# A change to a kernel

A Trainium2 kernel in raw Bass. Each change is traced through the code before it is run; then its result is given, and at the end why.

## The inputs

From the reference program:

~~~python
D_MODEL = 1024
BATCH = 1
SEQ = 2048
DEPTH = 1
GRID_W = 64
CTX_LEN = 256
RET_HEAD_DIM = 128
RET_WIDTH = D_MODEL // 2
RET_HEADS = RET_WIDTH // RET_HEAD_DIM
RET_CHUNK = 128
RET_EPS = 1e-5
ROPE_BASE = 10000.0
RWKV_HEAD_DIM = 64
RWKV_WIDTH = D_MODEL // 2
RWKV_HEADS = RWKV_WIDTH // RWKV_HEAD_DIM
DECAY_LORA = 64
ICLR_LORA = 64
GATE_LORA = 128
RWKV_EPS = 64e-5
N_EXPERTS = 16
EXPERT_FF = 1024
CAPACITY_FACTOR = 2
N_MOD = 6
NORM_EPS = 1e-6
STATE_SIZES = (RET_WIDTH, RET_WIDTH, RWKV_WIDTH, RWKV_WIDTH, DECAY_LORA, ICLR_LORA)
QUERY_SIZES = (RET_WIDTH, RET_WIDTH, RWKV_WIDTH, GATE_LORA, 2 * D_MODEL)
STATE_COLS = sum(STATE_SIZES)
IN_COLS = STATE_COLS + sum(QUERY_SIZES)
SHIFT_STATE_COLS = 2 * RWKV_WIDTH + DECAY_LORA + ICLR_LORA
SHIFT_QUERY_COLS = RWKV_WIDTH + GATE_LORA
SHIFT_COLS = SHIFT_STATE_COLS + SHIFT_QUERY_COLS
kernel_name = 'hybrid_retention_rwkv7_ecmoe_dit_layer'
_drawn_inputs = setup_inputs
def setup_inputs(seed: int = 0) -> dict:
    key = jax.random.key(seed)
    ks = iter(jax.random.split(key, 32))
    f32 = jnp.float32
    def nrm(shape, scale):
        return scale * jax.random.normal(next(ks), shape, f32)
    L, D = DEPTH, D_MODEL
    ret_init = jnp.log(-jnp.log1p(-(2.0 ** (-5.0 - jnp.arange(RET_HEADS, dtype=f32)))))
    return {
        'x': nrm((BATCH, SEQ, D), 1.0),
        'c': nrm((BATCH, D), 1.0),
        'ctx': nrm((BATCH, CTX_LEN, D), 1.0),
        'c_ctx': nrm((D,), 1.0),
        'w_mod': nrm((L, D, N_MOD * D), 0.5 * D ** -0.5),
        'b_mod': nrm((L, N_MOD * D), 0.02),
        'norm_g': 1.0 + nrm((L, 4, D), 0.05),
        'w_in': nrm((L, D, IN_COLS), D ** -0.5),
        'ret_log_decay': ret_init[None, None, :] + nrm((L, 2, RET_HEADS), 0.1),
        'ret_gn_g': 1.0 + nrm((L, RET_WIDTH), 0.05),
        'rwkv_mu': jax.random.uniform(next(ks), (L, 2, SHIFT_COLS), f32, 0.0, 0.5),
        'rwkv_k_k': 0.85 + nrm((L, RWKV_WIDTH), 0.05),
        'rwkv_k_a': 1.0 + nrm((L, RWKV_WIDTH), 0.05),
        'rwkv_r_k': nrm((L, RWKV_WIDTH), 0.1),
        'rwkv_w0': jax.random.uniform(next(ks), (L, 2, RWKV_WIDTH), f32, -6.0, 0.0),
        'rwkv_w2': nrm((L, 2, DECAY_LORA, RWKV_WIDTH), 0.5 * DECAY_LORA ** -0.5),
        'rwkv_a0': nrm((L, 2, RWKV_WIDTH), 0.1),
        'rwkv_a2': nrm((L, 2, ICLR_LORA, RWKV_WIDTH), ICLR_LORA ** -0.5),
        'rwkv_g2': nrm((L, GATE_LORA, RWKV_WIDTH), GATE_LORA ** -0.5),
        'rwkv_ln_g': 1.0 + nrm((L, RWKV_WIDTH), 0.05),
        'rwkv_ln_b': nrm((L, RWKV_WIDTH), 0.02),
        'w_br_ret': nrm((L, RET_WIDTH, D), RET_WIDTH ** -0.5),
        'w_br_rwkv': nrm((L, RWKV_WIDTH, D), RWKV_WIDTH ** -0.5),
        'w_out': nrm((L, D, D), D ** -0.5),
        'w_router': nrm((L, D, N_EXPERTS), D ** -0.5),
        'w_gate': nrm((L, N_EXPERTS, D, EXPERT_FF), D ** -0.5),
        'w_up': nrm((L, N_EXPERTS, D, EXPERT_FF), D ** -0.5),
        'w_down': nrm((L, N_EXPERTS, EXPERT_FF, D), EXPERT_FF ** -0.5),
    }
def setup_inputs(seed=0):
    import zlib
    import numpy as np
    out = dict(_drawn_inputs(seed))
    spreads = {}
    factors = {'rwkv_ln_b': 7.867, 'rwkv_a0': 3.592, 'rwkv_w2': 2.667}
    for name, (base, spread) in spreads.items():
        noise = np.random.default_rng([zlib.crc32(name.encode()), seed]).standard_normal(out[name].shape)
        drawn = base * np.exp(spread * noise) if base else spread * noise
        out[name] = jnp.asarray(drawn.astype(out[name].dtype))
    for name, factor in factors.items():
        out[name] = (out[name] * factor).astype(out[name].dtype)
    return out
~~~

## The kernel

This version passes the check below. Parts that the changes do not touch are left out, as marked.

~~~python
from contextlib import ExitStack
import numpy as np
import concourse.bass as bass
from concourse import mybir
F32 = mybir.dt.float32
F32R = mybir.dt.float32r
BF16 = mybir.dt.bfloat16
I32 = mybir.dt.int32
U32 = mybir.dt.uint32
ALU = mybir.AluOpType
ACT = mybir.ActivationFunctionType
AX = mybir.AxisListType
# ... lines 13 to 17 left out
NT = TOK // P
# ... lines 19 to 21 left out
HALF = 512
# ... lines 23 to 29 left out
Z_RK, Z_RV, Z_K, Z_V, Z_WA, Z_GD, Z_RQ, Z_R, Z_RG, Z_MG = 0, 4, 8, 12, 16, 17, 18, 22, 26, 30
# ... lines 31 to 97 left out
def rwkv_chunks(nc, T, hold):
    C, HC, NG, GH, LEV, B = P, 64, 2, 4, 5, 4
    SLABS = 2 * NT
    LAST = SLABS - 1
    with Room(nc, "rwc") as room:
# ... lines 103 to 143 left out
        exists = lambda j: 0 <= j < SLABS
        const_in, scan_in, low_ok, zero_ok, copy_ok = [sem(n) for n in ("const_in", "scan_in", "low_ok", "zero_ok", "copy_ok")]
        lds, lws, low_in = [[sem(f"{n}{d}") for d in range(2)] for n in ("lds", "lws", "low_in")]
        N = dict(um=1, am=1, m1=2, trm=3, bonm=1, t0m=2, xm=2 * LEV, tm=2 * LEV, ttm=LEV, em=2, gm=6, rhm0=1, rhm1=1, uum0=1, uum1=1, ym0=1, ym1=1, sm0=1, sm1=1,
                 m1d=4, xb0=2, tt0=2, xd=2 * LEV, ed=2, erc=2, gd=6, hadd0=1, hadd1=1, hup0=1, hup1=1,
                 scan=1, kd1=1, dd=1, kd2=1, dd2=1, bd=1, fld=1, dld=1, betad=1, kappad=1,
                 atb=2, tbc=2 * LEV, ttc=LEV - 1, t32=2, tt32=1, sgu=1, asg=1, eal=1, erho=1, ebk=1, fex=1, trc=3, bonc=1,
                 rhc0=1, rhc1=1, uc0=1, uc1=1, yc0=1, yc1=1, al=1, rho=1, bonp=1, imt=2, tth=1)
        S = {n: sem(n) for n in N}
# ... lines 153 to 156 left out
        def at(name, j, k=None):
            return N[name] * j + (N[name] if k is None else k) + START
# ... lines 159 to 162 left out
        def _(sp):
# ... lines 164 to 198 left out
            for h in range(SLABS + 3):
                if h + 2 < SLABS:
                    for n in ("am", "kd1", "kd2", "bd", "al", "rho", "bonp", "trm"):
                        sp.wait_ge(S[n], at(n, h))
                    load(h + 2)
                if h < SLABS:
# ... lines 205 to 209 left out
                if h == SLABS - 6:
# ... lines 211 to 216 left out
                    with nc.allow_non_contiguous_dma("decays of a head pair over the halves of the partitions, channel parameters over partitions"):
# ... lines 218 to 223 left out
            for t in range(2):
                sp.wait_ge(y_out[t], 16 * SLABS + START)
            sp.wait_ge(b_out, 16 * SLABS + START)
        @block.gpsimd
        def _(gp):
# ... lines 229 to 241 left out
            def bonus(j):
                gp.wait_ge(lds[j % 2], 16 * NLD * (j // 2 + 1) + START)
                gp.wait_ge(S["kd2"], at("kd2", j))
# ... lines 245 to 270 left out
            for h in range(SLABS):
# ... lines 272 to 279 left out
        def _(act):
            cp = lambda out, in_, n: act.activation(out, in_, ACT.Copy).then_inc(S[n], 1)
            def decays(j):
                act.wait_ge(S["um"], at("um", j))
                if j:
                    act.wait_ge(S["dd2"], at("dd2", j - 1))
                act.activation(sg[:, :, :], f4(PB[1]), ACT.Sigmoid).then_inc(S["sgu"], 1)
# ... lines 287 to 309 left out
            def carry(j):
                act.wait_ge(S["fld"], at("fld", j))
                if j >= B:
                    act.wait_ge(S["hup0"], at("hup0", j - B))
                act.activation(F[j % B][:, :, :, :], fl[:, :, :, None].to_broadcast([P, 2, 4, WD]), ACT.Exp, scale=-DEC).then_inc(S["fex"], 1)
            def coupling(j, g):
                act.wait_ge(S["m1d"], at("m1d", j, 2 * g + 2))
                if j:
                    act.wait_ge(S["xm"], at("xm", j - 1))
                cp(ATb[:, g, :, :], BK[j % B][:, GH * g:GH * g + GH, 0, :], "atb")
            def turned(j, k):
                act.wait_ge(S["trm"], at("trm", j, k + 1))
                if j >= B:
                    act.wait_ge(S["sm1"], at("sm1", j - B))
                dst, src = ((v_t, TTP), (beta_t, XB[0]), (kappa_t, XB[1]))[k]
                cp(dst[j % B][:, :], src[:, :], "trc")
            def bonus(j):
                act.wait_ge(S["bonm"], at("bonm", j))
                if j:
                    act.wait_ge(b_out, 16 * j + START)
                cp(bo[:, :], XB[0][:, 0:C], "bonc")
            def copies(l, j):
                for g in range(NG):
                    if l:
                        act.wait_ge(S["tm"], at("tm", j, 2 * (l - 1) + g + 1))
                    else:
                        act.wait_ge(S["t0m"], at("t0m", j, g + 1))
                    cp(Tb[:, g, :, :], h4(TP[g]), "tbc")
                if l:
                    act.wait_ge(S["ttm"], at("ttm", j, l))
                    cp(TTb[:, :, :, :].rearrange("p g h c -> p (g h c)"), TTP[:, :], "ttc")
            def right_side(j, t):
                z = side(turn_of(j, t))
                act.wait_ge(S[f"rhm{t}"], at(f"rhm{t}", j))
                cp(R[t][z, :], PB[t][z, :], f"rhc{t}")
            def solved(j, t):
                z = side(turn_of(j, t))
                act.wait_ge(S[f"uum{t}"], at(f"uum{t}", j))
                cp(U[t][z, :], PB[t][z, :], f"uc{t}")
            def outputs(j, t):
                z = side(1 - turn_of(j, t))
                act.wait_ge(S[f"ym{t}"], at(f"ym{t}", j))
                if j:
                    act.wait_ge(y_out[t], 16 * j + START)
                cp(yo[t][z, :], PB[t][z, :], f"yc{t}")
            def inverses(j):
                for g in range(NG):
                    act.wait_ge(S["tm"], at("tm", j, 2 * LEV - 1 + g))
                    if j:
                        act.wait_ge(S["em"], at("em", j - 1, g + 1))
                        act.wait_ge(S["imt"], at("imt", j - 1, g + 1))
                    cp(T32[:, g, :, :], h4(TP[g]), "t32")
                act.wait_ge(S["ttm"], at("ttm", j))
                if j:
                    act.wait_ge(S["gd"], at("gd", j - 1))
                    act.wait_ge(S["tth"], at("tth", j - 1))
                cp(TT32[:, :, :, :].rearrange("p g h c -> p (g h c)"), TTP[:, :], "tt32")
            decays(0)
            learning(0)
            scale_bk(0)
            scale_al(0)
            scale_rho(0)
            carry(0)
            act.wait_ge(const_in, 16 * NCONST + START)
            act.activation(ident2b[:, :], ident2[:, :], ACT.Copy).then_inc(copy_ok, 1)
            act.activation(firstb[:, :, :], first[:, :, :], ACT.Copy).then_inc(copy_ok, 1)
            for g in range(NG):
                coupling(0, g)
            for k in range(3):
                turned(0, k)
            decays(1)
            learning(1)
            bonus(0)
            copies(0, 0)
            for h in range(SLABS + 2):
                n, inverting, prepare = h + 1, h < SLABS, h + 1 < SLABS
                if exists(h - 2):
                    right_side(h - 2, 1)
                if inverting:
                    copies(1, h)
                if exists(h - 2):
                    solved(h - 2, 1)
                if prepare:
                    scale_bk(n)
                if inverting:
# ... lines 395 to 400 stand in the diff
                    copies(3, h)
                if prepare:
                    scale_rho(n)
                if exists(h - 2):
                    outputs(h - 2, 1)
                if exists(h - 1):
# ... lines 407 to 425 stand in the diff
                if h + 2 < SLABS:
                    learning(h + 2)
                if prepare:
                    bonus(n)
        @block.vector
        def _(ve):
            tt = ve.tensor_tensor
            def running(j):
                ve.wait_ge(S["sgu"], at("sgu", j))
                if j:
                    ve.wait_ge(S["dld"], at("dld", j - 1))
                ve.tensor_tensor_scan(L[:, :, :].rearrange("p q t -> p (q t)"), scanm[:, :, :].rearrange("p q t -> p (q t)"),
                                      sg[:, :, :].rearrange("p q t -> p (q t)"), 0.0, ALU.mult, ALU.add).then_inc(S["scan"], 1)
            def key1(j):
                ve.wait_ge(lds[j % 2], 16 * NLD * (j // 2 + 1) + START)
                ve.wait_ge(S["asg"], at("asg", j))
                if j:
                    ve.wait_ge(S["bonp"], at("bonp", j - 1))
                ve.scalar_tensor_tensor(kd[:, :, :], av[:, :, :], -1.0, ld[j % 2]["kka"][:, :, :], ALU.add, ALU.mult).then_inc(S["kd1"], 1)
            def centred(j):
                ve.wait_ge(S["scan"], at("scan", j))
                if j:
                    for n in ("ebk", "eal", "erho"):
                        ve.wait_ge(S[n], at(n, j - 1))
                tt(halves(D), halves(L), halves(L)[:, :, :, 31:32].to_broadcast([P, 4, 2, HC]), ALU.subtract).then_inc(S["dd"], 1)
            def key2(j):
                ve.wait_ge(S["kd1"], at("kd1", j))
                tt(kd[:, :, :], kd[:, :, :], ld[j % 2]["kS"][:, :, :], ALU.add).then_inc(S["kd2"], 1)
            def exclusive(j):
                ve.wait_ge(S["dd"], at("dd", j))
                tt(D2[:, :, :], D[:, :, :], sg[:, :, :], ALU.subtract).then_inc(S["dd2"], 1)
            def removal(j):
                ve.scalar_tensor_tensor(bb[:, :, :], av[:, :, :], -1.0, ld[j % 2]["kkn"][:, :, :], ALU.mult, ALU.mult).then_inc(S["bd"], 1)
            def carried(j):
                d = j % 2
                upto, after = halves(L)[:, :, :, 31], halves(D)[:, :, :, HC - 1]
                enter, leave = (upto, after) if d == 0 else (after, upto)
                s, o = turn_of(j, 0), turn_of(j, 1)
                if j:
                    ve.wait_ge(S["fex"], at("fex", j - 1))
                if j >= 2:
                    ve.wait_ge(S["dld"], at("dld", j - 2))
                tt(fl[:, 0, :], enter[:, :, s], dl[d][:, :], ALU.add)
                tt(fl[:, 1, :], enter[:, :, o], leave[:, :, s], ALU.add).then_inc(S["fld"], 1)
                ve.wait_ge(S["fld"], at("fld", j))
                ve.tensor_copy(dl[d][:, :], leave[:, :, o]).then_inc(S["dld"], 1)
            def scaled(j):
                ve.wait_ge(S["ebk"], at("ebk", j))
                ve.wait_ge(S["bd"], at("bd", j))
                if j:
                    ve.wait_ge(S["trm"], at("trm", j - 1))
                tt(beta[:, :, :], bb[:, :, :], e_bk[:, :, :], ALU.mult).then_inc(S["betad"], 1)
                tt(kappa[:, :, :], kd[:, :, :], e_bk[:, :, :], ALU.mult).then_inc(S["kappad"], 1)
            def masked(j, z):
                ve.wait_ge(S["m1"], at("m1", j, z + 1))
                if j >= B:
                    ve.wait_ge(S["ym1"], at("ym1", j - B))
                for o in range(2):
                    tt(BK[j % B][:, GH * z + o:GH * z + o + 3:2, :, :].rearrange("p q k c -> p q (k c)"),
                       MB[z][o][:, :].rearrange("p (q m) -> p q m", q=2),
                       quad[:, j % 2, :, :].rearrange("p k c -> p (k c)")[:, None, :].to_broadcast([P, 2, 4 * HC]), ALU.mult).then_inc(S["m1d"], 1)
            def seeds(j, g):
                ve.wait_ge(S["atb"], at("atb", j, g + 1))
                if j:
                    ve.wait_ge(S["ttm"], at("ttm", j - 1))
                tt(Xb[:, g, :, :], ATb[:, g, :, :], firstb[:, j % 2, None, :].to_broadcast([P, GH, HC]), ALU.mult).then_inc(S["xb0"], 1)
                ve.wait_ge(S["xb0"], at("xb0", j, g + 1))
                tt(TTb[:, g, :, :], Xb[:, g, :, :], ident2b[:, None, :].to_broadcast([P, GH, HC]), ALU.add).then_inc(S["tt0"], 1)
            def levels(l, j):
                for g in range(NG):
                    ve.wait_ge(S["xm"], at("xm", j, 2 * l + g + 1))
                    tt(Xb[:, g, :, :], h4(XB[g]), level[:, j % 2, l, None, :].to_broadcast([P, GH, HC]), ALU.mult).then_inc(S["xd"], 1)
            def errors(j, g):
                ve.wait_ge(S["em"], at("em", j, g + 1))
                ve.wait_ge(S["imt"], at("imt", j, g + 1))
                tt(Er[:, g, :, :], h4(RB[g]), ImT[:, g, :, :], ALU.add).then_inc(S["ed"], 1)
            def rounded_error(j, g):
                ve.wait_ge(S["ed"], at("ed", j, g + 1))
                ve.tensor_copy(ErH[:, g, :, :], Er[:, g, :, :]).then_inc(S["erc"], 1)
            def refine(r, j, g):
                ve.wait_ge(S["gm"], at("gm", j, 2 * r + g + 1))
                tt(Gr[j % 2][:, g, :, :], h4(RB[g]), TT32[:, g, :, :], ALU.add).then_inc(S["gd"], 1)
            def state(j, t):
                d = j % 2
                u, k = (j, 1) if t == 0 else (j + 2, 0)
                ve.wait_ge(S[f"sm{t}"], at(f"sm{t}", j))
                hb = Hb[d][:, :, :, :]
                for o in range(2):
                    r = side(o)
                    ins = tt(H[d][r, :, :], EB[r, 0:256].rearrange("p (q c) -> p q c", q=4), hb[r, :, o, :], ALU.add)
                ins.then_inc(S[f"hadd{t}"], 1)
                ve.wait_ge(S["fex"], at("fex", u))
                ve.wait_ge(S[f"hadd{t}"], at(f"hadd{t}", j))
                for o in range(2):
                    r = side(o)
                    ins = tt(Hb[d][r, :, o, :], H[d][r, :, :], F[u % B][r, k, :, :], ALU.mult)
                ins.then_inc(S[f"hup{t}"], 1)
            ve.wait_ge(scan_in, 16 + START)
            running(0)
            for part in (key1, centred, key2, exclusive, removal):
                part(0)
            ve.wait_ge(zero_ok, 1 + START)
            carried(0)
            scaled(0)
            ve.wait_ge(const_in, 16 * NCONST + START)
            ve.wait_ge(copy_ok, 2 + START)
            for z in range(2):
                masked(0, z)
            for g in range(NG):
                seeds(0, g)
            running(1)
            for h in range(SLABS + 2):
                n, inverting, prepare = h + 1, h < SLABS, h + 1 < SLABS
                if inverting:
                    levels(0, h)
                if exists(h - 1):
                    refine(1, h - 1, 0)
                    refine(1, h - 1, 1)
                if prepare:
                    centred(n)
                if inverting:
# ... lines 547 to 557 stand in the diff
                    key2(n)
                if exists(h - 2) and exists(h):
                    state(h - 2, 1)
# ... lines 561 to 569 stand in the diff
                    masked(n, 0)
                if exists(h - 1):
                    state(h - 1, 0)
                if prepare:
                    masked(n, 1)
                    for g in range(NG):
                        seeds(n, g)
                if inverting:
                    for g in range(NG):
                        errors(h, g)
                        rounded_error(h, g)
                    refine(0, h, 0)
                    refine(0, h, 1)
                if h + 2 < SLABS:
                    running(h + 2)
        @block.tensor
        def _(pe):
            mm = pe.matmul
            def decays(j):
                d = j % 2
                pe.wait_ge(lws[d], 32 * (j // 2 + 1) + START)
                if j:
                    pe.wait_ge(S["asg"], at("asg", j - 1))
                if j >= 4:
                    pe.wait_ge(S["yc1"], at("yc1", j - 4))
                for q in range(4):
                    m = mm(f4(PB[1])[:, q, :], w2[:, d, q * P:q * P + P], wS[d][:, :], start=True, stop=True)
                m.then_inc(S["um"], 1)
            def learning(j):
                d = j % 2
                pe.wait_ge(S["sgu"], at("sgu", j))
                for q in range(4):
                    m = mm(f4(PB[1])[:, q, :], a2[:, d, q * P:q * P + P], aS[d][:, :], start=True, stop=True)
                m.then_inc(S["am"], 1)
            def pairs(j, z):
                u = j % B
                if z == 0:
                    for n in ("betad", "kappad", "al", "rho"):
                        pe.wait_ge(S[n], at(n, j))
                    if j:
                        pe.wait_ge(S["xd"], at("xd", j - 1))
                elif j:
                    pe.wait_ge(S["t32"], at("t32", j - 1))
                for q in (2 * z, 2 * z + 1):
                    for k, src in enumerate((beta, kappa)):
                        for o in range(2):
                            for s in range(2):
                                r, c = side(o), (256 * (q % 2) + 128 * k)
                                m = mm(MB[z][o][side(s), c:c + 128].rearrange("p (a c) -> p a c", a=2), src[r, q, side(s)],
                                       AR[u][r, q, :, side(s)], start=True, stop=True)
                m.then_inc(S["m1"], 1)
            def turn(j, k):
                if k == 0:
                    pe.wait_ge(lds[j % 2], 16 * NLD * (j // 2 + 1) + START)
                    if j:
                        pe.wait_ge(S["tt32"], at("tt32", j - 1))
                else:
                    pe.wait_ge(S["m1d"], at("m1d", j, k))
                dst, src = ((TTP, ld[j % 2]["vS"]), (XB[0], beta), (XB[1], kappa))[k]
                for q in range(4):
                    m = pe.transpose(f4(dst)[:, q, :], src[:, q, :], ident[:, :])
                m.then_inc(S["trm"], 1)
            def bonus(j):
                pe.wait_ge(S["trc"], at("trc", j, 2))
                pe.wait_ge(S["bonp"], at("bonp", j))
                for q in range(4):
                    m = mm(XB[0][32 * q:32 * q + 32, 0:C], ones32[:, :], bon[:, q, :], start=True, stop=True, skip_group_check=True)
                m.then_inc(S["bonm"], 1)
            def inverse_seed(j):
                pe.wait_ge(S["m1d"], at("m1d", j))
                pe.wait_ge(S["trc"], at("trc", j, 1))
                for g in range(NG):
                    pe.wait_ge(S["tt0"], at("tt0", j, g + 1))
                    for h in range(GH):
                        for z in map(side, range(2)):
                            mm(h4(TP[g])[z, h, :], TTb[z, g, h, :], ident2b[z, :], start=(h == 0), stop=False, skip_group_check=True)
                    for z in map(side, range(2)):
                        m = mm(TTP[z, 256 * g:256 * g + 256], ident2b[z, :], TTb[z, g, :, :].rearrange("p h c -> p (h c)"),
                               start=(g == 0), stop=False, skip_group_check=True)
                    m.then_inc(S["t0m"], 1)
# ... lines 650 to 749 left out
            decays(0)
# ... lines 751 to 760 left out
            decays(1)
# ... lines 762 to 764 left out
            for h in range(SLABS + 2):
                p, n, inverting, prepare = h - 1, h + 1, h < SLABS, h + 1 < SLABS
# ... lines 767 to 805 left out
                if h + 2 < SLABS:
                    decays(h + 2)
                if inverting:
                    double(4, h)
                if prepare:
# ... lines 811 to 813 left out
                if prepare:
# ... lines 815 to 818 left out
                if prepare:
# ... lines 820 to 823 left out
                if prepare:
# ... lines 825 to 827 left out
                if h + 2 < SLABS:
# ... lines 829 to 831 left out
                if prepare:
                    bonus(n)
def rwkv_mix(nc, T, hold, carry):
# ... lines 835 to 840 left out
    with Room(nc, "mix") as room:
        sb, sem = room.sb, room.sem
        ident, ln, eps = hold["ident"], carry["ln"], sb("eps", [P, 1])
        spread = carry["spread"]
        y = [carry["y0"]] + [sb(f"y{u}", [P, 2, HALF]) for u in range(1, B)]
# ... lines 846 to 852 left out
        raw = [carry["yr"], sb("yw", [P, 4, W])]
# ... lines 854 to 859 left out
        y_in = [carry["y_in"]] + [sem(f"y_in{u}") for u in range(1, B)]
        rows_in = [sem(f"rows_in{u}") for u in range(B)]
        w_in, gate_in, raw_in = carry["w_in"], [sem(f"gate_in{u}") for u in range(NG)], carry["raw_in"]
# ... lines 863 to 1096 left out
        def _(act):
# ... lines 1098 to 1111 left out
            def weighted(t):
                u = t % 2
                act.wait_ge(y_turned, t + 1 + START)
                if t == 0:
                    act.wait_ge(carry["const_in"], 48)
# ... lines 1117 to 1174 left out
        def _(pe):
            def spread_bonus(t):
                if t == 0:
                    pe.wait_ge(carry["const_in"], 48)
# ... lines 1179 to 1252 left out
def mixer_output(nc, T, top, hold):
    NL, NW = LAT // P, 6
    with Room(nc, "mxo") as room:
# ... lines 1256 to 1279 left out
        (turned, h_ok, parted, ev_ok, logged, mx_ok, sub_ok, ex_ok, den_ok, rden_ok, af_ok, ar_ok, a_turned, a_ok) = [sem(n) for n in (
            "turned", "h_ok", "parted", "ev_ok", "logged", "mx_ok", "sub_ok", "ex_ok", "den_ok", "rden_ok", "af_ok", "ar_ok", "a_turned", "a_ok")]
# ... lines 1282 to 1337 left out
        def _(act):
# ... lines 1339 to 1350 left out
            def moved(n):
                act.wait_ge(turned, n + 1 + START)
# ... lines 1353 to 1391 left out
        def _(ve):
# ... lines 1393 to 1405 left out
            for n in range(NL):
# ... lines 1407 to 1423 left out
                if n >= 2:
                    ve.wait_ge(xh_out[u], 16 * (n // 2) + START)
                    ve.wait_ge(turned, n - 1 + START)
# ... lines 1427 to 1442 left out
        def _(pe):
# ... lines 1444 to 1461 left out
            def turn(n):
# ... lines 1463 to 1467 left out
                t.then_inc(turned, 1)
# ... lines 1469 to 1503 left out
def choose(nc, T, top, first):
# ... lines 1505 to 1508 left out
    A, bits, ident, same, before, blocks, lanes, rep, slots = [top[n] for n in (
        "A", "bits", "ident", "same", "before", "blocks", "lanes", "rep", "slots")]
    raw, wh, wl, xg, offs, zero = [first[n] for n in ("raw", "wh", "wl", "xg", "offs", "zero")]
    with Room(nc, "cho") as room:
# ... lines 1513 to 1531 left out
        (cand_ok, cnt_ok, tot_ok, kept_ok, t_ok, step, summed, turned, hot_ok, found, placed, owned, zero_ok) = [sem(n) for n in (
            "cand_ok", "cnt_ok", "tot_ok", "kept_ok", "t_ok", "step", "summed", "turned", "hot_ok", "found", "placed", "owned", "zero_ok")]
# ... lines 1534 to 1560 left out
        def _(ve):
# ... lines 1562 to 1617 left out
            ve.wait_ge(turned, 1 + START)
# ... lines 1619 to 1648 left out
        def _(pe):
# ... lines 1650 to 1664 left out
            m.then_inc(turned, 1)
# ... lines 1666 to 1677 left out
def experts(nc, T, top, first):
# ... lines 1679 to 1682 left out
    with Room(nc, "exp", start=START) as room:
# ... lines 1684 to 1695 left out
        (made, made0, turned, x_hi, x_lo, silu_ok, hid_ok, h_turned, h_hi, h_lo, rows_ok, row0_ok,
         spent, spent_v) = [sem(n) for n in ("made", "made0", "turned",
# ... lines 1698 to 1735 left out
        def _(gp):
# ... lines 1737 to 1743 left out
            def body(u, i, n):
                gp.wait_ge(turned, n * 2 + 2 + START)
# ... lines 1746 to 1773 left out
        def _(pe):
            def turn(t, n):
# ... lines 1776 to 1779 left out
                m.then_inc(turned, 1)
# ... lines 1781 to 1796 left out
            m.then_inc(turned, 1)
# ... lines 1798 to 1827 left out
        def _(act):
            def move(t, n, src=tp):
                act.wait_ge(turned, n * 2 + (t + 1) + START)
# ... lines 1831 to 1996 left out
def project(nc, T, ident, pick, rowmod, scale, biasT, cond, weights, tokens, channels, modulation):
# ... lines 1998 to 2001 left out
    S = len(ORDER)
# ... lines 2003 to 2032 left out
    with Room(nc, "fro", start=0) as room:
# ... lines 2034 to 2064 left out
        (const_ok, keep_ok, sums, root, recips, scaled, turned, hv_a, hv_v, hi_done, lo_done, mod_made, mod_moved, mod_added,
         late_ok, late_t, late_r, late_out, zeroed, zero_out) = [sem(n) for n in (
            "const_ok", "keep_ok", "sums", "root", "recips", "scaled", "turned", "hv_a", "hv_v", "hi_done", "lo_done", "mod_made", "mod_moved",
# ... lines 2068 to 2076 left out
        def _(sp):
            def rows_in(n):
                sp.wait_ge(turned, n - 2)
# ... lines 2080 to 2154 left out
                        gp.dma_start(tiled[kind + "S"][p, :, at:at + end - j0], y).then_inc(y_out[i % 4], 16)
# ... lines 2156 to 2187 left out
        def _(act):
# ... lines 2189 to 2199 left out
            def apply(n):
                r = int(n < CT)
                act.wait_ge(turned, n + 1)
# ... lines 2203 to 2309 left out
        def _(pe):
            def turn(n):
# ... lines 2312 to 2317 left out
                t.then_inc(turned, 1)
# ... lines 2319 to 2389 left out
        def _(ve):
# ... lines 2391 to 2396 left out
            def apply(n):
                r = int(n < CT)
                ve.wait_ge(turned, n + 1)
# ... lines 2400 to 2503 left out
def retention(nc, T, hold, carry):
# ... lines 2505 to 2508 left out
    with Room(nc, "ret") as room:
# ... lines 2510 to 2549 left out
        def _(sp):
# ... lines 2551 to 2584 left out
            for n in range(LAT // C):
# ... lines 2586 to 2591 left out
                if n == 11:
                    for u in range(2):
                        sp.wait_ge(y_out[u], 32 + START)
                    sp.dma_start(carry["yr"][:, :, :], T["yrT"].rearrange("(k p) t -> p k t", p=P)[:, :, 0:4 * C]).then_inc(carry["raw_in"], 16)
                    sp.dma_start(carry["y0"][:, :, :], T["y"][:, CTX:CTX + P, :].rearrange("d p c -> p d c")).then_inc(carry["y_in"], 16)
                    sp.dma_start(carry["spread"][:, :, :], T["spread"]).then_inc(carry["const_in"], 16)
                    with nc.allow_non_contiguous_dma("channel parameters over partitions"):
                        for j, name in enumerate(("rwkv_ln_g", "rwkv_ln_b")):
                            sp.dma_start(carry["ln"][:, j, :], T[name].rearrange("a (t p) -> p (a t)", p=P)).then_inc(carry["const_in"], 16)
                    sp.wait_ge(q_rot, NB + START)
                    for u in range(4):
                        sp.dma_start(hold["tab"][:, u, :], T["w_br_ret"][0][u * P:(u + 1) * P, :]).then_inc(carry["w_in"][u], 16)
# ... lines 2604 to 2946 left out
def tile_order():
# ... lines 2948 to 2950 left out
    turned = ctx[0:4] + [ctx[5], ctx[4], (Z_GD, "gd", 0, ACT.Copy)] + ctx[6:9] + [(Z_R + p, "r", p, ACT.Copy) for p in range(4)]
# ... lines 2952 to 2954 left out
    for i in range(46):
        if i % 3 == 1 and nt < 14:
            rest.append(turned[nt])
# ... lines 2958 to 2984 left out
    out.update(quad=quad, level=level, first=first)
# ... lines 2986 to 3033 left out
def build(nc, arrays):
# ... lines 3035 to 3040 left out
    with Room(nc, "hold", start=0) as room:
# ... lines 3042 to 3046 left out
        with Room(nc, "carry", start=0) as part:
            carry = {"yr": part.sb("yr", [P, 4, 512]), "y0": part.sb("y0", [P, 2, HALF]), "y_in": part.sem("y_in"), "raw_in": part.sem("raw_in"),
                     "w_in": [part.sem(f"w_in{u}") for u in range(4)], "spread": part.sb("spread", [2 * WH, 4, P]), "ln": part.sb("ln", [P, 2, 4]),
                     "const_in": part.sem("const_in")}
            retention(nc, T, hold, carry)
            rwkv_mix(nc, T, hold, carry)
# ... lines 3053 to 3064 left out
~~~

## The check

Each version is built for the chip and then run in the instruction-level simulator with its race detector on. The run must end, and the outputs must be finite and agree with the reference within bounds. A version can fail by a data race, a semaphore race, a deadlock, NaN or inf, wrong values, a read of memory that it has not written, or a refusal by the build. The simulator fills memory that was never written with NaN and refuses most reads of bytes that still belong to an earlier tile.

## Change 1, to the kernel above

~~~diff
--- before.py
+++ after.py
@@ -395,6 +395,7 @@
                     copies(2, h)
                 if prepare:
                     scale_al(n)
+                    carry(n)
                 if exists(h - 1):
                     right_side(h - 1, 0)
                 if inverting:
@@ -407,19 +408,18 @@
                     solved(h - 1, 0)
                 if inverting:
                     copies(4, h)
-                if prepare:
-                    carry(n)
+                if h + 2 < SLABS:
+                    decays(h + 2)
                 if inverting:
                     inverses(h)
                 if prepare:
                     coupling(n, 0)
                 if exists(h - 1):
                     outputs(h - 1, 0)
-                if h + 2 < SLABS:
-                    decays(h + 2)
                 if prepare:
+                    turned(n, 0)
                     coupling(n, 1)
-                    for k in range(3):
+                    for k in range(1, 3):
                         turned(n, k)
                 if prepare:
                     copies(0, n)
@@ -547,11 +547,13 @@
                     levels(1, h)
                 if prepare:
                     exclusive(n)
+                    carried(n)
                 if exists(h - 1):
                     refine(2, h - 1, 0)
                     refine(2, h - 1, 1)
                 if prepare:
                     key1(n)
+                    removal(n)
                 if inverting:
                     levels(2, h)
                 if prepare:
@@ -561,9 +563,7 @@
                 if inverting:
                     levels(3, h)
                 if prepare:
-                    removal(n)
                     scaled(n)
-                    carried(n)
                 if inverting:
                     levels(4, h)
                 if prepare:
~~~

### Trace

1. Hunks in order.
   - ACT: `carry(n)` goes up to follow `scale_al(n)` (fl, F[n%4], fld, hup0, fex).
   - ACT: `decays(h + 2)` goes above `inverses(h)` (PB[1], sg, um, dd2, sgu). `turned(n, 0)` goes before `coupling(n, 1)` (TTP, v_t, trm, trc against ATb, atb).
   - DVE: `carried(n)` follows `exclusive(n)` (L, D, dl, fl, fld, dld). `removal(n)` follows `key1(n)` (av, bb, bd).
   - DVE: both leave their old places around `scaled(n)`.
   Each call still runs once per slab, so the totals in `N` hold.

2. Does `carried(n)` read finished L and D? At h=0, n=1, `centred(1)` waits scan(1) and writes D with dd. `exclusive(1)` waits dd(1), and `carried(1)` comes after it. L and D are complete. Its writes to fl need the ACT read finished: `ve.wait_ge(S["fex"], at("fex", j - 1))` gives fex(0), from the prologue `carry(0)`. dl[1] has its starting value through zero_ok. At h=5, n=6, fex(5) and dld(4) come from earlier iterations. The write to dl[0] follows a wait on fld(6), so both adds have finished.

3. Can L or D be overwritten under the moved reads? `running(h + 2)` waits dld(h+1), so it waits for `carried(n)`. `centred(n+1)` follows that on DVE. At the last prepare (n=SLABS-1) neither successor exists. This hazard is guarded by the same semaphores as before.

4. `removal(n)` has no wait of its own; who orders av? `key1(n)` just before it waits asg(n), so av is written. bb was last read by `scaled(n-1)`. `masked(n-1, 0)` waited m1, and PE `pairs` waits betad before producing it, so that read is over. For the next overwrite of av, ACT `learning(h + 2)` follows `coupling(n, 1)`, whose m1d depends through m1 and betad on bd(n). `scaled(n)` still waits bd(n) explicitly.

5. Could early `carry(n)` overwrite a live F? F[n%4] held slab n-4. It is read by `state(n-4, 0)` with k=1 and by `state(n-6, 1)`, where u=n-4. ACT waits hup0(n-4). On DVE, hup1(n-6) is in iteration n-4 and hup0(n-4) in iteration n-3, so the wait covers both. For n=6 these are hup0(2) in iteration 3 and hup1(0) in iteration 2.

6. Is there a cycle through carry? ACT needs fld(n). DVE reaches `carried(n)` after levels 0 and 1, `refine(1, h-1, ...)`, centred and exclusive. ACT has already passed `copies(2, h)`. Centred asks for ebk, eal and erho of n-1 only, and carried for fex(n-1). None of these printed waits asks for the later `right_side(h-1, 0)` or `copies(3, h)`. The gm matmuls are left out, but they refine slab h-1, whose T32 and TT32 were copied one iteration earlier.

7. Is there a cycle through `decays(h + 2)`? PE issues its own `decays(h + 2)` before `double(4, h)`. It waits asg(h+1), done at the end of ACT's previous iteration, and yc1(h-2), from `outputs(h - 2, 1)` earlier in this one. The lws load waits at SP iteration h for slab h results; the following SP lines 205 to 209 and PE lines 767 to 805 are left out. sg is free once dd2(h+1) arrives, and DVE signals that early in iteration h. `running(h+1)` ran before it. At h=0 this is slab 2; at h=SLABS-3 it is the last slab, and later trips skip both sides.

8. Does PB[1] collide? ACT reads it after um. PE `learning(h+2)` writes it only after `pe.wait_ge(S["sgu"], at("sgu", j))`. The PSUM rule that a bank and quadrant be semaphore-guarded holds here.

9. sgu formerly came after t32, tt32, yc0 and the first atb. Did anything lean on that? `pairs(j, 1)` waits t32 directly and `turn(j, 0)` waits tt32 directly. PB[0]'s copy yc0(h-1) still precedes trc(n,1) and trc(n,2) on ACT, and PE `bonus(n)` waits trc(n,2) before the next iteration. DVE `seeds` waits atb itself.

10. Does `turned(n, 0)` before `coupling(n, 1)` stall? It needs trm(n,1); PE's `turn(n, 0)` needs lds and tt32(h), and `inverses(h)` is already issued. It does not need atb(n,2). `inverse_seed(n)` needs trc(n,1) and tt0, so it follows that turn. v_t[n%4] is protected by sm1(n-4). The counts are unchanged: k=0 gives trc 1, while k=1,2 give 2 and 3. `coupling(n, 1)` waits m1d(n,4) from `masked(n, 1)`, which needs t32(h), already issued.

11. No fault is found. The riskiest access is `carried(n)` rewriting fl and reading D earlier, closed by fex(n-1) and by dd(n) through exclusive. The residual risk is a left-out PE or SP wait that makes um(h+2) depend on `inverses(h)` or yc0(h-1). The forecast is a pass.

Verdict before the run: it passes the check (chance of passing: 88 in 100).

### Result

The version failed with a data race.

~~~text
RaceCondition: Single-core race (core 0)
READ(rwc__kd) without proper synchronization with prior op WRITE(rwc__kd) which is DVE instruction #684, but this READ is only synchronized with DVE instructions through #683.
Prior Instruction I-15095 : DVE TensorTensor wait:S[rwc__kd1]>=2 out=[dt.float32@rwc__kd_set:[[512, 128], [1, 512]]] in=[dt.float32@rwc__kd_set:[[512, 128], [1, 512]], dt.float32@rwc__kS1_set:[[512, 128], [1, 512]]] op=AluOpType.add  update:S[rwc__kd2]++1
Current Instruction I-15104 : DVE TensorTensor out=[dt.float32@rwc__kappa_set:[[512, 128], [1, 512]]] in=[dt.float32@rwc__kd_set:[[512, 128], [1, 512]], dt.float32@rwc__e_bk_set:[[512, 128], [1, 512]]] op=AluOpType.mult  update:S[rwc__kappad]++1
~~~

## Trying a fix

The prior write I-15095 is the in-place add of `key2`, DVE instruction #684. The current read I-15104 is the kappa multiply of `scaled`, synchronized only through #683. `scaled` waits `ebk` and `bd`, never `kd2`. Before the change, `removal(n)` came after `key2(n)` on DVE, so its `bd` also covered the write to `kd`. Moving it behind `key1(n)` puts `levels(2, h)` and `key2(n)` after it, and `bd` no longer covers #684. #683 is then the second multiply of `levels(2, h)`, likely covered by the `xm` wait of `levels(3, h)`. Queue order alone does not make the read safe. The repair must make kappa wait for `kd2` of its own slab. A wait in `scaled` names the real dependence and keeps the moved `removal(n)`; the prologue gets it too.

~~~diff
--- before.py
+++ after.py
@@ -473,4 +473,5 @@
                 ve.wait_ge(S["ebk"], at("ebk", j))
                 ve.wait_ge(S["bd"], at("bd", j))
+                ve.wait_ge(S["kd2"], at("kd2", j))
                 if j:
                     ve.wait_ge(S["trm"], at("trm", j - 1))
~~~

`key2(n)` precedes `scaled(n)` on DVE in the prologue and in every preparing trip, so `kd2` always arrives and no cycle is added. One increment per slab matches `N`, and the next one follows this wait on the same engine. `carried(n)` keeps its `dd`, `fex` and `dld` guards. `key1` and `removal` share the `asg` and `lds` waits. What remains is a left-out PE, Pool or ACT line that leaned on the old order and was hidden by this fault. Chance of passing: 88 in 100.

The patched version passed the check.

The run confirms that `kd2` was the missing wait and that no further fault shows in the simulator; the patched version was not run on a chip. The added wait names the semaphore of the producing add and keeps every move of the change. It stands before the `beta` multiply as well, which does not read `kd`; only the `kappa` multiply needs it. The repair did not have to wait on `kd2` itself: a wait on a later signal that covers the add, as `bd` was in the old order, would also do. The tie of #683 to the `xm` wait was a guess at left-out lines, marked as likely.

## Why change 1 failed

The Trainium skill (VectorE: DVE Perf Modes) says that a same-engine read-after-write is unsafe unwaited, but that one intervening DVE op removed the stale read when measured. Before the change, `ve.wait_ge(S["bd"], at("bd", j))` protected `kd` only because `removal` stood after `key2`. Here two `levels(3, h)` multiplies and the `beta` multiply intervene, so likely only the checker objects.

The trace in hindsight. Step 4 went wrong. It asked who orders `av` and `bb` around the moved `removal(n)`, and closed on "`scaled(n)` still waits bd(n) explicitly". That holds for `bb`, but the step did not ask what else `bd` protected.

`scaled` has a second multiply, which reads `kd`. Finding a wait for each operand of both multiplies would have left `kd` in slabs 1 and 2, where no `state(h - 2, 1)` runs between, covered only by the position of `removal` after `key2`. The diff takes `removal(n)` ahead of `key2(n)`, and both places can be read in the printed code.

Step 9 asked whether anything leaned on the old place of `sgu`, but no step asked the same of `bd`. Step 11's finding of no fault, its ranking of `carried(n)` as the riskiest access and its forecast of a pass were therefore wrong. The orderings of `fl`, `D` and `L` in steps 2 and 3 hold, and the patched version keeps those moves and passes in the simulator.

To carry over. When an instruction that signals a semaphore moves earlier on its in-order queue, list everything that each wait on that semaphore used to cover, including writes by other instructions it has now overtaken. Match each operand of the waiting consumer to a wait that still covers its producer.
